# A change to a kernel

A Trainium2 kernel in Tile. Each change is traced through the code before it is run; then its result is given, and at the end why.

## The inputs

From the reference program:

~~~python
D_MODEL = 2048
BATCH = 1
SEQ = 256
DEPTH = 1
POOL_WIDTH = 1024
POOL_GROUPS = 4
POOL_WINDOWS = (2, 4, 8, 16)
POOL_GROUP_DIM = POOL_WIDTH // POOL_GROUPS
CONF_WIDTH = 1024
CONF_KERNEL = 31
SCONV_WIDTH = 1024
SCONV_KERNEL = 3
N_BRANCH = 3
OFF_POOL = POOL_WIDTH
OFF_CONF = OFF_POOL + 2 * CONF_WIDTH
OFF_SCONV = OFF_CONF + 3 * SCONV_WIDTH
D_IN = OFF_SCONV + N_BRANCH * D_MODEL
D_FF = 5504
FFN_KERNEL = 3
EPS = 1e-6
kernel_name = 'hybrid_pool_conformer_shortconv_block'
_drawn_inputs = setup_inputs
def setup_inputs(seed: int = 0) -> dict:
    key = jax.random.key(seed)
    ks = jax.random.split(key, 24)
    L, D = DEPTH, D_MODEL
    nrm = lambda k, shape, fan: jax.random.normal(k, shape, jnp.float32) * (fan ** -0.5)
    gain = lambda k, shape: 1.0 + 0.05 * jax.random.normal(k, shape, jnp.float32)
    small = lambda k, shape: 0.02 * jax.random.normal(k, shape, jnp.float32)
    return {
        'x': jax.random.normal(ks[0], (BATCH, SEQ, D), jnp.float32),
        'norm1_g': gain(ks[1], (L, D)),
        'w_in': nrm(ks[2], (L, D, D_IN), D),
        'gate_b': small(ks[3], (L, N_BRANCH * D)),
        'pool_w': nrm(ks[4], (L, POOL_GROUPS, POOL_GROUP_DIM, POOL_GROUP_DIM), POOL_GROUP_DIM),
        'pool_scale': gain(ks[5], (L, POOL_WIDTH)),
        'pool_proj': nrm(ks[6], (L, POOL_WIDTH, D), POOL_WIDTH),
        'conf_conv_w': nrm(ks[7], (L, CONF_KERNEL, CONF_WIDTH), CONF_KERNEL),
        'conf_conv_b': small(ks[8], (L, CONF_WIDTH)),
        'conf_ln_g': gain(ks[9], (L, CONF_WIDTH)),
        'conf_ln_b': small(ks[10], (L, CONF_WIDTH)),
        'conf_proj': nrm(ks[11], (L, CONF_WIDTH, D), CONF_WIDTH),
        'sconv_w': nrm(ks[12], (L, SCONV_KERNEL, SCONV_WIDTH), SCONV_KERNEL),
        'sconv_proj': nrm(ks[13], (L, SCONV_WIDTH, D), SCONV_WIDTH),
        'w_o': nrm(ks[14], (L, D, D), D),
        'norm2_g': gain(ks[15], (L, D)),
        'ffn_up': nrm(ks[16], (L, D, 2 * D_FF), D),
        'ffn_conv_w': nrm(ks[17], (L, FFN_KERNEL, 2 * D_FF), FFN_KERNEL),
        'ffn_down': nrm(ks[18], (L, D_FF, D), D_FF),
        'final_g': gain(ks[19], (D,)),
    }
def setup_inputs(seed=0):
    import zlib
    import numpy as np
    out = dict(_drawn_inputs(seed))
    spreads = {}
    factors = {'gate_b': 8.0,
     'pool_scale': 2.673,
     'conf_conv_b': 4.905,
     'conf_ln_g': 3.379,
     'conf_ln_b': 8.0,
     'norm2_g': 2.854}
    for name, (base, spread) in spreads.items():
        noise = np.random.default_rng([zlib.crc32(name.encode()), seed]).standard_normal(out[name].shape)
        drawn = base * np.exp(spread * noise) if base else spread * noise
        out[name] = __import__('jax').numpy.asarray(drawn.astype(out[name].dtype))
    for name, factor in factors.items():
        out[name] = (out[name] * factor).astype(out[name].dtype)
    return out
~~~

## The kernel

This version passes the check below.

~~~python
from collections import deque
from contextlib import ExitStack
import numpy as np
import concourse.bass as bass
import concourse.tile as tile
from concourse import mybir
from concourse.masks import make_identity
from concourse._compat import with_exitstack
F32 = mybir.dt.float32
F32R = mybir.dt.float32r
AF = mybir.ActivationFunctionType
ALU = mybir.AluOpType
PSUM = bass.MemoryType.PSUM
P = 128
S = 256
D = 2048
KD = D // P
W = 1024
KW = W // P
FF = 5504
KF = FF // P
EPS = 1e-6
CK = 31
POOL_WINDOWS = (2, 4, 8, 16)
_SIZES = (
    ("g1", KD), ("gate_b", 3 * KD), ("pool_scale", KW), ("conf_w", KW * CK), ("conf_b", KW),
    ("ln_g", KW), ("ln_b", KW), ("sconv_w", KW * 3), ("g2", KD), ("ffn_w", 2 * KF * 3),
)
VOFF, NV = {}, 0
for _n, _s in _SIZES:
    VOFF[_n] = NV
    NV += _s
@with_exitstack
def hybrid_block(ctx: ExitStack, tc, xT, x, vec, w_in, pool_w, pool_p, conf_p, sconv_p, w_o, up, down, fg, out):
    nc = tc.nc
    const = ctx.enter_context(tc.tile_pool(name="const", bufs=1))
    wp = ctx.enter_context(tc.tile_pool(name="wp", bufs=3))
    hp = ctx.enter_context(tc.tile_pool(name="hp", bufs=1))
    psg = ctx.enter_context(tc.tile_pool(name="psg", bufs=3, space=PSUM))
    psm = ctx.enter_context(tc.tile_pool(name="psm", bufs=2, space=PSUM))
    def load_raw(src):
        raw = wp.tile([P, 1024], F32, name="raw", bufs=5)
        n = 1
        for d in src.shape[1:]:
            n *= d
        v = raw[:, 0:n]
        if len(src.shape) == 3:
            v = v.rearrange("p (a b) -> p a b", a=src.shape[1])
        nc.sync.dma_start(v, src)
        return v, n
    def load_w(src, dst=None):
        raw, n = load_raw(src)
        kt = src.shape[1]
        if dst is None:
            wh = wp.tile([P, 1024], F32R, name="wh")
            wl = wp.tile([P, 1024], F32R, name="wl")
            dst = [w[:, 0:n].rearrange("p (a b) -> p a b", a=kt) for w in (wh, wl)]
        nc.scalar.copy(dst[0], raw)
        nc.vector.tensor_sub(dst[1], raw, dst[0].bitcast(F32))
        return dst
    posts = deque()
    background = deque()
    def run_posts():
        while posts:
            posts.popleft()()
    def tick(n=1):
        for _ in range(min(n, len(background))):
            background.popleft()()
    def gemm_t(src, act, nk, kt=4, ticks=0, at=1, before=None):
        ps = psg.tile([P, 2, 512], F32, name="g")
        for i, k0 in enumerate(range(0, nk, kt)):
            n = min(kt, nk - k0)
            if before is not None:
                before(k0, n)
            wh, wl = load_w(src[:, k0:k0 + n, :])
            for kk in range(n):
                for j in range(2):
                    nc.tensor.matmul(ps[:, j, :], lhsT=wh[:, kk, j * P:(j + 1) * P], rhs=act[:, k0 + kk, :],
                                     start=(k0 + kk == 0), stop=False)
            for kk in range(n):
                for j in range(2):
                    nc.tensor.matmul(ps[:, j, 0:S], lhsT=wl[:, kk, j * P:(j + 1) * P], rhs=act[:, k0 + kk, 0:S],
                                     start=False, stop=(k0 + kk == nk - 1))
            if i == at or k0 + n == nk:
                run_posts()
            tick(ticks)
        return ps
    def first_weights(src, n=2):
        return [load_w(src[:, 2 * i:2 * i + 2, :]) for i in range(n)]
    def gemm_n(src, act, nk, kt=2, ahead=(), last=None, finish=None):
        ps = psg.tile([P, 2, 512], F32, name="g")
        def products(ts, k0, wh, wl):
            n = wh.shape[1]
            for kk in range(n):
                k = k0 + kk
                for t in ts:
                    nc.tensor.matmul(ps[:, t, :], lhsT=act[:, k, t * P:(t + 1) * P], rhs=wh[:, kk, :],
                                     start=(k == 0), stop=False)
                    nc.tensor.matmul(ps[:, t, :], lhsT=act[:, k, S + t * P:S + (t + 1) * P], rhs=wh[:, kk, :],
                                     start=False, stop=False)
            for kk in range(n):
                k = k0 + kk
                for t in ts:
                    nc.tensor.matmul(ps[:, t, :], lhsT=act[:, k, t * P:(t + 1) * P], rhs=wl[:, kk, :],
                                     start=False, stop=(k == nk - 1))
        nb = nk - (8 if last is not None else 0)
        for i, k0 in enumerate(range(0, nb, kt)):
            n = min(kt, nb - k0)
            products((0, 1), k0, *(ahead[i] if i < len(ahead) else load_w(src[:, k0:k0 + n, :])))
            if i == 1:
                run_posts()
        if last is not None:
            chunks = [(k0, load_w(src[:, k0:k0 + 2, :], [last[:, o + k0 - nb:o + k0 - nb + 2, :] for o in (0, 8)]))
                      for k0 in range(nb, nk, 2)]
            for t in range(2):
                for k0, w in chunks:
                    products((t,), k0, *w)
                finish(t, ps)
        return ps
    def fold(ps, pool, out=None, scale=None, bufs=2):
        b = pool.tile([P, 2, S], F32, name="fold_b", bufs=2)
        nc.scalar.copy(b, ps[:, :, S:2 * S])
        if out is None:
            out = pool.tile([P, 2, S], F32, name="fold_o", bufs=bufs)
        nc.vector.tensor_add(out, ps[:, :, 0:S], b)
        if scale is not None:
            nc.vector.tensor_mul(out, out, scale.unsqueeze(1).broadcast_to([P, 2, S]))
        return out
    def split(dst, src):
        nc.scalar.copy(dst[:, :, 0:S], src)
        nc.vector.tensor_sub(dst[:, :, S:2 * S], src, dst[:, :, 0:S].bitcast(F32))
    def rstd_of(ss, width, name):
        r = const.tile([P, 2], F32, name=name)
        nc.vector.tensor_scalar(r, ss, 1.0 / width, EPS, op0=ALU.mult, op1=ALU.add)
        nc.gpsimd.tensor_tensor(r, r, neg_half, op=ALU.pow)
        return r
    def spread(col, dst):
        ps = psm.tile([P, 512], F32, name="m")
        bc = const.tile([P, 2, P], F32, name="bc")
        for t in range(2):
            nc.vector.tensor_scalar_mul(bc[:, t, :], ones, col[:, t:t + 1])
        for t in range(2):
            nc.tensor.matmul(ps[:, t * P:(t + 1) * P], lhsT=bc[:, t, :], rhs=ident, start=True, stop=True)
        nc.scalar.copy(dst, ps[:, 0:S])
    hT = hp.tile([P, KD, 2 * S], F32R, name="hT")
    g1 = const.tile([P, KD], F32, name="g1")
    nc.scalar.dma_start(g1, vec[:, 0:KD])
    vecs = const.tile([P, NV], F32, name="vecs")
    def V(name, i, n=1):
        o = VOFF[name] + i
        return vecs[:, o:o + n]
    ident = const.tile([P, P], F32, name="ident")
    make_identity(nc, ident)
    ones = const.tile([P, P], F32, name="ones")
    nc.gpsimd.memset(ones, 1.0)
    neg_half = const.tile([P, 2], F32, name="neg_half")
    nc.gpsimd.memset(neg_half, -0.5)
    rcount = const.tile([P, 2, 16], F32, name="rcount")
    for i in range(16):
        nc.gpsimd.memset(rcount[:, :, i:i + 1], float(np.float32(1.0) / np.float32(i + 1)))
    rstd2 = const.tile([P, S], F32, name="rstd2")
    mix = ctx.enter_context(ExitStack())
    brp = mix.enter_context(tc.tile_pool(name="brp", bufs=1))
    bA = brp.tile([P, KW, 2 * S], F32R, name="bA")
    bB = brp.tile([P, KW, 2 * S], F32R, name="bB")
    bC = brp.tile([P, KW, 2 * S], F32R, name="bC")
    mp = mix.enter_context(tc.tile_pool(name="mp", bufs=1))
    VP = S + CK - 1
    NCW = KW * (VP + S)
    cw = mp.tile([P, KD * 2 * S], F32, name="confwork", tag="M")
    vpad = cw[:, 0:KW * VP].rearrange("p (c s) -> p c s", c=KW)
    acc = cw[:, KW * VP:NCW].rearrange("p (c s) -> p c s", c=KW)
    lnp = mix.enter_context(tc.tile_pool(name="lnp", bufs=1))
    zstack = mix.enter_context(ExitStack())
    zp = zstack.enter_context(tc.tile_pool(name="zp", bufs=2))
    held = {}
    rstd1 = lnp.tile([P, S], F32, name="rstd1")
    rstd1sq = lnp.tile([P, S], F32, name="rstd1sq")
    ss1 = const.tile([P, 2], F32, name="ss1")
    def load_h(k0, n):
        raw, _ = load_raw(xT[:, k0:k0 + n, :])
        for kk in range(n):
            k = k0 + kk
            nc.scalar.activation(hT[:, k, 0:S], raw[:, kk, :], AF.Copy, scale=g1[:, k:k + 1])
            nc.vector.scalar_tensor_tensor(hT[:, k, S:2 * S], raw[:, kk, :], g1[:, k:k + 1], hT[:, k, 0:S].bitcast(F32),
                                           op0=ALU.mult, op1=ALU.subtract)
    def load_x0():
        held["x0"] = x0 = zp.tile([P, 2, D], F32, name="x0", tag="L", bufs=1)
        nc.sync.dma_start(vecs, vec)
        for t in range(2):
            nc.sync.dma_start(x0[:, t, :], x[t * P:(t + 1) * P, :])
    def row_sums(t):
        nc.scalar.activation(bB[:, 0:4, :], held["x0"][:, t, :].rearrange("p (a b) -> p a b", a=4), AF.Square,
                             accum_out=ss1[:, t:t + 1])
    def first_rstd():
        spread(rstd_of(ss1, D, "r1"), rstd1)
        nc.vector.tensor_mul(rstd1sq, rstd1, rstd1)
    def conv_tap(c, j):
        def go():
            src = vpad[:, c, j:j + S]
            w = V("conf_w", c * CK + j)
            if j == 0:
                nc.scalar.activation(acc[:, c, :], src, AF.Identity, bias=V("conf_b", c), scale=w)
            else:
                nc.vector.scalar_tensor_tensor(acc[:, c, :], src, w, acc[:, c, :], op0=ALU.mult, op1=ALU.add)
        return go
    def token_sums(src, dst):
        ps = psm.tile([P, 512], F32, name="m")
        for t in range(2):
            for c in range(KW):
                nc.tensor.matmul(ps[:, t:t + 1], lhsT=src[:, c, t * P:(t + 1) * P], rhs=ones[:, 0:1],
                                 start=(c == 0), stop=(c == KW - 1))
        nc.scalar.copy(dst, ps[:, 0:2])
    ln_sum = const.tile([P, 2], F32, name="ln_sum")
    ln_sq = const.tile([P, 2], F32, name="ln_sq")
    ln_mean = const.tile([P, 2], F32, name="ln_mean")
    ln_row = lnp.tile([P, S], F32, name="ln_row")
    ln_rrow = lnp.tile([P, S], F32, name="ln_rrow")
    def ln_1():
        token_sums(acc, ln_sum)
        nc.vector.tensor_scalar_mul(ln_mean, ln_sum, 1.0 / W)
        spread(ln_mean, ln_row)
    def ln_2(h):
        def go():
            a = acc[:, 4 * h:4 * h + 4, :]
            nc.vector.tensor_sub(a, a, ln_row.unsqueeze(1).broadcast_to([P, 4, S]))
            nc.scalar.activation(vpad[:, 4 * h:4 * h + 4, 0:S], a, AF.Square)
        return go
    def ln_3():
        token_sums(vpad, ln_sq)
        spread(rstd_of(ln_sq, W, "ln_r"), ln_rrow)
    def ln_4(h):
        def go():
            a = acc[:, 4 * h:4 * h + 4, :]
            nc.vector.tensor_mul(a, a, ln_rrow.unsqueeze(1).broadcast_to([P, 4, S]))
        return go
    def ln_5(i):
        def go():
            a = acc[:, 2 * i:2 * i + 2, :]
            sg = lnp.tile([P, 2, S], F32, name="lsig")
            for j in range(2):
                c = 2 * i + j
                nc.scalar.activation(sg[:, j, :], acc[:, c, :], AF.Sigmoid, bias=V("ln_b", c), scale=V("ln_g", c))
                nc.vector.tensor_scalar(acc[:, c, :], acc[:, c, :], V("ln_g", c), V("ln_b", c),
                                        op0=ALU.mult, op1=ALU.add)
            nc.vector.tensor_mul(a, a, sg)
            split(bB[:, 2 * i:2 * i + 2, :], a)
        return go
    OFF_CONF, OFF_SCONV = 4, 12
    def z_group(g, fn, **kw):
        ps = gemm_t(w_in[g], hT, KD, **kw)
        posts.append(lambda: fn(ps))
    def conf_val(ps):
        held["val"] = fold(ps, zp, scale=rstd1)
    def conf_gate(i):
        def go(ps):
            gte = fold(ps, zp, scale=rstd1)
            nc.scalar.activation(gte, gte, AF.Sigmoid)
            nc.vector.tensor_mul(vpad[:, 2 * i:2 * i + 2, CK - 1:VP], held["val"], gte)
            for j in range(CK):
                background.append(conv_tap(2 * i, j))
                background.append(conv_tap(2 * i + 1, j))
        return go
    nc.gpsimd.memset(vpad[:, :, 0:CK - 1], 0.0)
    for i in range(4):
        if i == 0:
            background.extend([lambda: None, load_x0, lambda: None, lambda: None, lambda: None, lambda: None,
                               lambda: row_sums(0), lambda: row_sums(1), first_rstd])
            z_group(OFF_CONF, conf_val, kt=2, ticks=1, before=load_h)
        else:
            z_group(OFF_CONF + i, conf_val, ticks=1)
        z_group(OFF_CONF + 4 + i, conf_gate(i), ticks=1)
    pl = zp.tile([P, KW, 2 * S], F32R, name="pl", tag="L", bufs=1)
    UP = S + 16
    def pool_group(i, win):
        def go(ps):
            u = zp.tile([P, 2, UP], F32, name="u", bufs=1)
            nc.gpsimd.memset(u[:, :, 0:16], 0.0)
            fold(ps, zp, out=u[:, :, 16:UP], scale=rstd1)
            cur, sh = u, 1
            while sh < win:
                nxt = zp.tile([P, 2, UP], F32, name="us", bufs=2)
                nc.vector.tensor_add(nxt[:, :, 2 * sh - 1:UP], cur[:, :, 2 * sh - 1:UP], cur[:, :, sh - 1:UP - sh])
                cur, sh = nxt, 2 * sh
            pooled = zp.tile([P, 2, S], F32, name="fold_o")
            ud = u[:, :, 16:UP]
            nc.vector.scalar_tensor_tensor(pooled, cur[:, :, 16:UP], 1.0 / win, ud, op0=ALU.mult, op1=ALU.subtract)
            n = win - 1
            nc.vector.tensor_mul(pooled[:, :, 0:n], cur[:, :, 16:16 + n], rcount[:, :, 0:n])
            nc.vector.tensor_sub(pooled[:, :, 0:n], pooled[:, :, 0:n], ud[:, :, 0:n])
            split(pl[:, 2 * i:2 * i + 2, :], pooled)
        return go
    for i, win in enumerate(POOL_WINDOWS):
        z_group(i, pool_group(i, win), ticks=1)
    def sconv_c(ps):
        held["c"] = fold(ps, zp)
    def sconv_h(ps):
        pp = zp.tile([P, 2, UP], F32, name="pp", tag="u", bufs=1)[:, :, 0:S + 2]
        hsv = fold(ps, zp)
        nc.gpsimd.memset(pp[:, :, 0:2], 0.0)
        nc.vector.tensor_mul(hsv, hsv, held["c"])
        nc.vector.tensor_mul(pp[:, :, 2:S + 2], hsv, rstd1sq.unsqueeze(1).broadcast_to([P, 2, S]))
        held["pp"] = pp
    def sconv_b(i):
        def go(ps):
            pp = held["pp"]
            bgv = fold(ps, zp, scale=rstd1)
            cv = zp.tile([P, 2, UP], F32, name="cv", tag="us")[:, :, 0:S]
            for j in range(2):
                c = 3 * (2 * i + j)
                nc.scalar.activation(cv[:, j, :], pp[:, j, 0:S], AF.Copy, scale=V("sconv_w", c))
                for q in (1, 2):
                    nc.vector.scalar_tensor_tensor(cv[:, j, :], pp[:, j, q:q + S], V("sconv_w", c + q),
                                                   cv[:, j, :], op0=ALU.mult, op1=ALU.add)
            nc.vector.tensor_mul(cv, cv, bgv)
            split(bC[:, 2 * i:2 * i + 2, :], cv)
        return go
    def pool_mix(g, ps):
        def go():
            b = zp.tile([P, 2, S], F32, name="fold_b")
            for j in range(2):
                sc = V("pool_scale", 2 * g + j)
                nc.scalar.activation(b[:, j, :], ps[:, j, S:2 * S], AF.Copy, scale=sc)
                nc.vector.scalar_tensor_tensor(b[:, j, :], ps[:, j, 0:S], sc, b[:, j, :], op0=ALU.mult, op1=ALU.add)
            split(bA[:, 2 * g:2 * g + 2, :], b)
        return go
    for i in range(4):
        z_group(OFF_SCONV + 4 + i, sconv_c, ticks=1)
        z_group(OFF_SCONV + 8 + i, sconv_h, ticks=1)
        z_group(OFF_SCONV + i, sconv_b(i), ticks=1)
        posts.append(pool_mix(i, gemm_t(pool_w[i], pl[:, 2 * i:2 * i + 2, :], 2)))
    background.append(ln_1)
    background.extend([ln_2(0), ln_2(1), ln_3, ln_4(0), ln_4(1)])
    background.extend(ln_5(i) for i in range(4))
    total = zp.tile([P, KD, S], F32, name="total", tag="L", bufs=1)
    def gate(b, n, ps):
        def go():
            sg = fold(ps, zp, scale=rstd1)
            for j in range(2):
                nc.scalar.activation(sg[:, j, :], sg[:, j, :], AF.Sigmoid, bias=V("gate_b", KD * b + 2 * n + j))
            held["sg"] = sg
        return go
    def add_branch(b, n, ps):
        def go():
            tot = total[:, 2 * n:2 * n + 2, :]
            sg = held["sg"]
            if b == 0:
                fold(ps, zp, out=tot)
                nc.vector.tensor_mul(tot, tot, sg)
            else:
                br = fold(ps, zp)
                nc.vector.tensor_mul(br, br, sg)
                nc.vector.tensor_add(tot, tot, br)
            if b == 1:
                split(held["merged"][:, 2 * n:2 * n + 2, :], tot)
        return go
    def branch(b, n, proj, act, ticks=0):
        posts.append(gate(b, n, gemm_t(w_in[24 + 8 * b + n], hT, KD, ticks=ticks)))
        posts.append(add_branch(b, n, gemm_t(proj[n], act, KW, ticks=ticks)))
    for n in range(8):
        branch(0, n, pool_p, bA, 2)
        branch(2, n, sconv_p, bC, 2)
    tick(len(background))
    held["merged"] = merged = mp.tile([P, KD, 2 * S], F32R, name="merged", tag="M")
    for n in range(8):
        branch(1, n, conf_p, bB)
    ahead = first_weights(w_o[0])
    run_posts()
    zstack.close()
    xp = ctx.enter_context(tc.tile_pool(name="x1", bufs=1, side="right"))
    x1 = xp.tile([P, 2, D], F32, name="x1")
    nc.sync.dma_start(x1, x.rearrange("(t p) d -> p t d", p=P))
    scratch = xp.tile([P, 512], F32, name="scratch")
    ss2 = const.tile([P, 2, 4], F32, name="ss2")
    sst = const.tile([P, 2], F32, name="sst")
    def residual(ps, xs, ss):
        nc.vector.tensor_add(xs, ps, xs)
        nc.scalar.activation(scratch, xs, AF.Square, accum_out=ss)
    h2 = hp.tile([P, KD, 2 * S], F32R, name="hT")
    def norm_chunk(n, ps):
        def go():
            for t in range(2):
                residual(ps[:, t, :], x1[:, t, 512 * n:512 * n + 512], ss2[:, t, n:n + 1])
            for q in range(2):
                pt = psm.tile([P, 512], F32, name="m")
                for r in range(2):
                    k = 4 * n + 2 * q + r
                    for t in range(2):
                        nc.tensor.transpose(pt[:, r * S + t * P:r * S + (t + 1) * P], x1[:, t, k * P:(k + 1) * P], ident)
                for r in range(2):
                    k = 4 * n + 2 * q + r
                    v = pt[:, r * S:(r + 1) * S]
                    nc.scalar.activation(h2[:, k, 0:S], v, AF.Copy, scale=V("g2", k))
                    nc.vector.scalar_tensor_tensor(h2[:, k, S:2 * S], v, V("g2", k), h2[:, k, 0:S].bitcast(F32),
                                                   op0=ALU.mult, op1=ALU.subtract)
        return go
    def second_rstd():
        nc.vector.reduce_sum(sst, ss2, axis=mybir.AxisListType.X)
        spread(rstd_of(sst, D, "r2"), rstd2)
    for n in range(4):
        posts.append(norm_chunk(n, gemm_n(w_o[n], merged, KD, ahead=ahead)))
        ahead = ()
    mix.close()
    fpool = ctx.enter_context(tc.tile_pool(name="fp", bufs=1))
    fa = fpool.tile([P, KF, 2 * S], F32R, name="fa")
    background.extend([lambda: None, lambda: None, second_rstd])
    with tc.tile_pool(name="up", bufs=2) as upp:
        def up_group(j, ps):
            def go():
                sp = upp.tile([P, 2, S + 2], F32, name="sp")
                nc.gpsimd.memset(sp[:, :, 0:2], 0.0)
                fold(ps, upp, out=sp[:, :, 2:S + 2], scale=rstd2)
                cv = upp.tile([P, 2, S], F32, name="cv")
                for h in range(2):
                    c = 3 * (h * KF + j)
                    nc.scalar.activation(cv[:, h, :], sp[:, h, 0:S], AF.Copy, scale=V("ffn_w", c))
                    for q in (1, 2):
                        nc.vector.scalar_tensor_tensor(cv[:, h, :], sp[:, h, q:q + S], V("ffn_w", c + q), cv[:, h, :],
                                                       op0=ALU.mult, op1=ALU.add)
                nc.scalar.activation(cv[:, 0, :], cv[:, 0, :], AF.Silu)
                nc.vector.tensor_mul(cv[:, 0, :], cv[:, 0, :], cv[:, 1, :])
                split(fa[:, j:j + 1, :], cv[:, 0:1, :])
            return go
        for j in range(KF):
            posts.append(up_group(j, gemm_t(up[j], h2, KD, at=0 if j == 0 else 1, ticks=1)))
        ahead = first_weights(down[0])
        run_posts()
    ss3 = const.tile([P, 2, 4], F32, name="ss3")
    part = const.tile([P, 2], F32, name="part")
    fin = ctx.enter_context(tc.tile_pool(name="fin", bufs=1))
    fgb = fin.tile([P, D], F32, name="fgb")
    nc.sync.dma_start(fgb, fg.broadcast_to([P, D]))
    ov = out.rearrange("(t p) d -> p t d", p=P)
    def take(n, ps):
        def go():
            for t in range(2):
                residual(ps[:, t, :], x1[:, t, 512 * n:512 * n + 512], ss3[:, t, n:n + 1])
            xs = x1[:, :, 512 * n:512 * n + 512]
            nc.vector.tensor_mul(xs, xs, fgb[:, 512 * n:512 * n + 512].unsqueeze(1).broadcast_to([P, 2, 512]))
            if n == 2:
                nc.vector.reduce_sum(part, ss3[:, :, 0:3], axis=mybir.AxisListType.X)
                nc.vector.tensor_scalar(part, part, 1.0 / D, EPS, op0=ALU.mult, op1=ALU.add)
        return go
    def finish(t, ps):
        r = const.tile([P, 1], F32, name=f"r3{t}")
        residual(ps[:, t, :], x1[:, t, 1536:D], ss3[:, t, 3:4])
        nc.vector.tensor_scalar(r, ss3[:, t, 3:4], 1.0 / D, part[:, t:t + 1], op0=ALU.mult, op1=ALU.add)
        nc.gpsimd.tensor_tensor(r, r, neg_half[:, 0:1], op=ALU.pow)
        nc.scalar.activation(x1[:, t, 0:768], x1[:, t, 0:768], AF.Copy, scale=r)
        nc.scalar.dma_start(ov[:, t, 0:768], x1[:, t, 0:768])
        nc.vector.tensor_scalar_mul(x1[:, t, 768:1536], x1[:, t, 768:1536], r)
        nc.sync.dma_start(ov[:, t, 768:1536], x1[:, t, 768:1536])
        nc.vector.scalar_tensor_tensor(x1[:, t, 1536:D], x1[:, t, 1536:D], r, fgb[:, 1536:D], op0=ALU.mult, op1=ALU.mult)
        nc.sync.dma_start(ov[:, t, 1536:D], x1[:, t, 1536:D])
    for n in range(3):
        posts.append(take(n, gemm_n(down[n], fa, KF, ahead=ahead)))
        ahead = ()
    room = hp.tile([P, 16, 512], F32R, name="hT")
    gemm_n(down[3], fa, KF, last=room, finish=finish)
def _tiles(w, width):
    k, n = w.shape
    return np.ascontiguousarray(w.reshape(k // P, P, n // width, width).transpose(2, 1, 0, 3))
def _cols(v):
    v = v.reshape(-1, v.shape[-1])
    r, c = v.shape
    return v.reshape(r, c // P, P).transpose(2, 1, 0).reshape(P, -1)
def kernel(**inputs):
    import concourse.bacc as _bacc
    import concourse.tile as _tile
    from concourse.bass_utils import run_bass_kernel_spmd as _run
    a = {k: np.asarray(v) for k, v in inputs.items()}
    x = np.ascontiguousarray(a["x"][0])
    up = a["ffn_up"][0].reshape(D, 2, KF, P).transpose(0, 2, 1, 3).reshape(D, 2 * FF)
    arrays = {
        "xT": np.ascontiguousarray(x.T.reshape(KD, P, S).transpose(1, 0, 2)),
        "x": x,
        "vec": np.ascontiguousarray(np.concatenate([_cols(v) for v in (
            a["norm1_g"][0], a["gate_b"][0], a["pool_scale"][0], a["conf_conv_w"][0], a["conf_conv_b"][0],
            a["conf_ln_g"][0], a["conf_ln_b"][0], a["sconv_w"][0], a["norm2_g"][0], a["ffn_conv_w"][0])], axis=1)),
        "w_in": _tiles(a["w_in"][0], 256),
        "pool_w": np.ascontiguousarray(a["pool_w"][0].reshape(4, 2, P, 256).transpose(0, 2, 1, 3)),
        "pool_p": _tiles(a["pool_proj"][0], 256),
        "conf_p": _tiles(a["conf_proj"][0], 256),
        "sconv_p": _tiles(a["sconv_proj"][0], 256),
        "w_o": _tiles(a["w_o"][0], 512),
        "up": _tiles(up, 256),
        "down": _tiles(a["ffn_down"][0], 512),
        "fg": np.ascontiguousarray(a["final_g"].reshape(1, D)),
    }
    nc = _bacc.Bacc("TRN2", target_bir_lowering=False, num_devices=1)
    args = [nc.dram_tensor(f"in_{k}", v.shape, mybir.dt.from_np(v.dtype), kind="ExternalInput").ap() for k, v in arrays.items()]
    args.append(nc.dram_tensor("out_0", (S, D), F32, kind="ExternalOutput").ap())
    with _tile.TileContext(nc) as tc:
        hybrid_block(tc, *args)
    r = _run(nc, [{f"in_{k}": v for k, v in arrays.items()}], core_ids=[0])
    return r.results[0]["out_0"].reshape(1, S, D)
~~~

## The check

Each version is built for the chip and then run in the instruction-level simulator with its race detector on. The run must end, and the outputs must be finite and agree with the reference within bounds. A version can fail by a data race, a semaphore race, a deadlock, NaN or inf, wrong values, a read of memory that it has not written, or a refusal by the build. The simulator fills memory that was never written with NaN and refuses most reads of bytes that still belong to an earlier tile. Tile gives a tile its slot at its first write; tiles of one tag take their slots in the order in which the code first writes them, while other ready work may be reordered; a deadlock over slots is found when the kernel is built.

## Change 1, to the kernel above

~~~diff
--- before.py
+++ after.py
@@ -1,3 +1,4 @@
+import math
 from collections import deque
 from contextlib import ExitStack
 import numpy as np
@@ -38,15 +39,14 @@
     hp = ctx.enter_context(tc.tile_pool(name="hp", bufs=1))
     psg = ctx.enter_context(tc.tile_pool(name="psg", bufs=3, space=PSUM))
     psm = ctx.enter_context(tc.tile_pool(name="psm", bufs=2, space=PSUM))
+    held = {}
     def load_raw(src):
         raw = wp.tile([P, 1024], F32, name="raw", bufs=5)
-        n = 1
-        for d in src.shape[1:]:
-            n *= d
+        n = math.prod(src.shape[1:])
         v = raw[:, 0:n]
         if len(src.shape) == 3:
             v = v.rearrange("p (a b) -> p a b", a=src.shape[1])
-        nc.sync.dma_start(v, src)
+        held["load"] = nc.sync.dma_start(v, src).ins
         return v, n
     def load_w(src, dst=None):
         raw, n = load_raw(src)
@@ -56,20 +56,26 @@
             wl = wp.tile([P, 1024], F32R, name="wl")
             dst = [w[:, 0:n].rearrange("p (a b) -> p a b", a=kt) for w in (wh, wl)]
         nc.scalar.copy(dst[0], raw)
-        nc.vector.tensor_sub(dst[1], raw, dst[0].bitcast(F32))
+        held["split"] = nc.vector.tensor_sub(dst[1], raw, dst[0].bitcast(F32)).ins
         return dst
     posts = deque()
     background = deque()
+    due = [0]
     def run_posts():
         while posts:
             posts.popleft()()
-    def tick(n=1):
-        for _ in range(min(n, len(background))):
-            background.popleft()()
-    def gemm_t(src, act, nk, kt=4, ticks=0, at=1, before=None):
+    def pause(n):
+        return [lambda: None] * n
+    def tick(n):
+        due[0] += n if background else -due[0]
+        while due[0] >= 1 and background:
+            due[0] -= 1
+            with tc.issue_after(held["split"]):
+                background.popleft()()
+    def gemm_t(src, act, nk, ticks=0, at=1, cuts=None, before=None):
         ps = psg.tile([P, 2, 512], F32, name="g")
-        for i, k0 in enumerate(range(0, nk, kt)):
-            n = min(kt, nk - k0)
+        cuts = cuts or [(k0, min(4, nk - k0)) for k0 in range(0, nk, 4)]
+        for i, (k0, n) in enumerate(cuts):
             if before is not None:
                 before(k0, n)
             wh, wl = load_w(src[:, k0:k0 + n, :])
@@ -81,27 +87,31 @@
                 for j in range(2):
                     nc.tensor.matmul(ps[:, j, 0:S], lhsT=wl[:, kk, j * P:(j + 1) * P], rhs=act[:, k0 + kk, 0:S],
                                      start=False, stop=(k0 + kk == nk - 1))
-            if i == at or k0 + n == nk:
+            tick(ticks)
+            if at is not None and i == min(at, len(cuts) - 1):
                 run_posts()
-            tick(ticks)
         return ps
     def first_weights(src, n=2):
         return [load_w(src[:, 2 * i:2 * i + 2, :]) for i in range(n)]
     def gemm_n(src, act, nk, kt=2, ahead=(), last=None, finish=None):
-        ps = psg.tile([P, 2, 512], F32, name="g")
+        if last is None:
+            ps = psg.tile([P, 2, 512], F32, name="g")
+            out = [ps[:, t, :] for t in range(2)]
+        else:
+            out = [psm.tile([P, 512], F32, name="m") for t in range(2)]
         def products(ts, k0, wh, wl):
             n = wh.shape[1]
             for kk in range(n):
                 k = k0 + kk
                 for t in ts:
-                    nc.tensor.matmul(ps[:, t, :], lhsT=act[:, k, t * P:(t + 1) * P], rhs=wh[:, kk, :],
+                    nc.tensor.matmul(out[t], lhsT=act[:, k, t * P:(t + 1) * P], rhs=wh[:, kk, :],
                                      start=(k == 0), stop=False)
-                    nc.tensor.matmul(ps[:, t, :], lhsT=act[:, k, S + t * P:S + (t + 1) * P], rhs=wh[:, kk, :],
+                    nc.tensor.matmul(out[t], lhsT=act[:, k, S + t * P:S + (t + 1) * P], rhs=wh[:, kk, :],
                                      start=False, stop=False)
             for kk in range(n):
                 k = k0 + kk
                 for t in ts:
-                    nc.tensor.matmul(ps[:, t, :], lhsT=act[:, k, t * P:(t + 1) * P], rhs=wl[:, kk, :],
+                    nc.tensor.matmul(out[t], lhsT=act[:, k, t * P:(t + 1) * P], rhs=wl[:, kk, :],
                                      start=False, stop=(k == nk - 1))
         nb = nk - (8 if last is not None else 0)
         for i, k0 in enumerate(range(0, nb, kt)):
@@ -115,8 +125,8 @@
             for t in range(2):
                 for k0, w in chunks:
                     products((t,), k0, *w)
-                finish(t, ps)
-        return ps
+                finish(t, out[t])
+        return out
     def fold(ps, pool, out=None, scale=None, bufs=2):
         b = pool.tile([P, 2, S], F32, name="fold_b", bufs=2)
         nc.scalar.copy(b, ps[:, :, S:2 * S])
@@ -153,6 +163,8 @@
     make_identity(nc, ident)
     ones = const.tile([P, P], F32, name="ones")
     nc.gpsimd.memset(ones, 1.0)
+    warm = const.tile([P, 1], F32, name="warm")
+    nc.scalar.activation(warm, ones[:, 0:1], AF.Sigmoid)
     neg_half = const.tile([P, 2], F32, name="neg_half")
     nc.gpsimd.memset(neg_half, -0.5)
     rcount = const.tile([P, 2, 16], F32, name="rcount")
@@ -173,10 +185,10 @@
     lnp = mix.enter_context(tc.tile_pool(name="lnp", bufs=1))
     zstack = mix.enter_context(ExitStack())
     zp = zstack.enter_context(tc.tile_pool(name="zp", bufs=2))
-    held = {}
     rstd1 = lnp.tile([P, S], F32, name="rstd1")
     rstd1sq = lnp.tile([P, S], F32, name="rstd1sq")
-    ss1 = const.tile([P, 2], F32, name="ss1")
+    ss1 = const.tile([P, 2, 2], F32, name="ss1")
+    sst1 = const.tile([P, 2], F32, name="sst1")
     def load_h(k0, n):
         raw, _ = load_raw(xT[:, k0:k0 + n, :])
         for kk in range(n):
@@ -184,16 +196,18 @@
             nc.scalar.activation(hT[:, k, 0:S], raw[:, kk, :], AF.Copy, scale=g1[:, k:k + 1])
             nc.vector.scalar_tensor_tensor(hT[:, k, S:2 * S], raw[:, kk, :], g1[:, k:k + 1], hT[:, k, 0:S].bitcast(F32),
                                            op0=ALU.mult, op1=ALU.subtract)
-    def load_x0():
-        held["x0"] = x0 = zp.tile([P, 2, D], F32, name="x0", tag="L", bufs=1)
-        nc.sync.dma_start(vecs, vec)
-        for t in range(2):
-            nc.sync.dma_start(x0[:, t, :], x[t * P:(t + 1) * P, :])
-    def row_sums(t):
-        nc.scalar.activation(bB[:, 0:4, :], held["x0"][:, t, :].rearrange("p (a b) -> p a b", a=4), AF.Square,
-                             accum_out=ss1[:, t:t + 1])
+    def row_sums(i):
+        t, h = divmod(i, 2)
+        raw, _ = load_raw(x[t * P:(t + 1) * P, 1024 * h:1024 * (h + 1)])
+        nc.scalar.activation(bB[:, 0:2, :], raw.rearrange("p (a b) -> p a b", a=2), AF.Square, accum_out=ss1[:, t, h:h + 1])
+    def load_vecs():
+        with tc.issue_after(held["load"]):
+            nc.sync.dma_start(vecs, vec)
+    def mean_squares():
+        nc.vector.reduce_sum(sst1, ss1, axis=mybir.AxisListType.X)
+        held["r1"] = rstd_of(sst1, D, "r1")
     def first_rstd():
-        spread(rstd_of(ss1, D, "r1"), rstd1)
+        spread(held["r1"], rstd1)
         nc.vector.tensor_mul(rstd1sq, rstd1, rstd1)
     def conv_tap(c, j):
         def go():
@@ -204,22 +218,18 @@
             else:
                 nc.vector.scalar_tensor_tensor(acc[:, c, :], src, w, acc[:, c, :], op0=ALU.mult, op1=ALU.add)
         return go
-    def token_sums(src, dst):
-        ps = psm.tile([P, 512], F32, name="m")
-        for t in range(2):
-            for c in range(KW):
-                nc.tensor.matmul(ps[:, t:t + 1], lhsT=src[:, c, t * P:(t + 1) * P], rhs=ones[:, 0:1],
-                                 start=(c == 0), stop=(c == KW - 1))
-        nc.scalar.copy(dst, ps[:, 0:2])
-    ln_sum = const.tile([P, 2], F32, name="ln_sum")
-    ln_sq = const.tile([P, 2], F32, name="ln_sq")
-    ln_mean = const.tile([P, 2], F32, name="ln_mean")
     ln_row = lnp.tile([P, S], F32, name="ln_row")
     ln_rrow = lnp.tile([P, S], F32, name="ln_rrow")
+    def channel_sum(src):
+        for h in (4, 2, 1):
+            nc.gpsimd.tensor_add(vpad[:, 0:h, 0:S], src[:, 0:h, :], src[:, h:2 * h, :])
+            src = vpad[:, :, 0:S]
+    def token_row(dst):
+        ps = psm.tile([P, 512], F32, name="m")
+        nc.tensor.matmul(ps[:, 0:S], lhsT=ones, rhs=vpad[:, 0, 0:S], start=True, stop=True)
+        nc.scalar.activation(dst, ps[:, 0:S], AF.Copy, scale=1.0 / W)
     def ln_1():
-        token_sums(acc, ln_sum)
-        nc.vector.tensor_scalar_mul(ln_mean, ln_sum, 1.0 / W)
-        spread(ln_mean, ln_row)
+        channel_sum(acc)
     def ln_2(h):
         def go():
             a = acc[:, 4 * h:4 * h + 4, :]
@@ -227,8 +237,14 @@
             nc.scalar.activation(vpad[:, 4 * h:4 * h + 4, 0:S], a, AF.Square)
         return go
     def ln_3():
-        token_sums(vpad, ln_sq)
-        spread(rstd_of(ln_sq, W, "ln_r"), ln_rrow)
+        channel_sum(vpad[:, :, 0:S])
+    def ln_mean_squares():
+        ps = psm.tile([P, 512], F32, name="m")
+        for t in range(2):
+            nc.tensor.matmul(ps[:, t:t + 1], lhsT=vpad[:, 0, t * P:(t + 1) * P], rhs=ones[:, 0:1], start=True, stop=True)
+        held["ln_r"] = rstd_of(ps[:, 0:2], W, "ln_r")
+    def ln_rstd():
+        spread(held["ln_r"], ln_rrow)
     def ln_4(h):
         def go():
             a = acc[:, 4 * h:4 * h + 4, :]
@@ -262,14 +278,15 @@
                 background.append(conv_tap(2 * i + 1, j))
         return go
     nc.gpsimd.memset(vpad[:, :, 0:CK - 1], 0.0)
-    for i in range(4):
-        if i == 0:
-            background.extend([lambda: None, load_x0, lambda: None, lambda: None, lambda: None, lambda: None,
-                               lambda: row_sums(0), lambda: row_sums(1), first_rstd])
-            z_group(OFF_CONF, conf_val, kt=2, ticks=1, before=load_h)
-        else:
-            z_group(OFF_CONF + i, conf_val, ticks=1)
-        z_group(OFF_CONF + 4 + i, conf_gate(i), ticks=1)
+    z_group(OFF_CONF, conf_val, before=load_h, cuts=[(0, 1), (1, 1), *((k, 2) for k in range(2, KD, 2))])
+    background.extend([*pause(1), lambda: row_sums(0), lambda: row_sums(1), lambda: row_sums(2)])
+    z_group(OFF_CONF + 4, conf_gate(0), ticks=1, at=None)
+    background.extend([lambda: row_sums(3), load_vecs, mean_squares, first_rstd])
+    z_group(OFF_CONF + 1, conf_val, ticks=1, at=3)
+    z_group(OFF_CONF + 5, conf_gate(1), ticks=1.5)
+    for i in (2, 3):
+        z_group(OFF_CONF + i, conf_val, ticks=1.5)
+        z_group(OFF_CONF + 4 + i, conf_gate(i), ticks=1.5)
     pl = zp.tile([P, KW, 2 * S], F32R, name="pl", tag="L", bufs=1)
     UP = S + 16
     def pool_group(i, win):
@@ -291,7 +308,7 @@
             split(pl[:, 2 * i:2 * i + 2, :], pooled)
         return go
     for i, win in enumerate(POOL_WINDOWS):
-        z_group(i, pool_group(i, win), ticks=1)
+        z_group(i, pool_group(i, win))
     def sconv_c(ps):
         held["c"] = fold(ps, zp)
     def sconv_h(ps):
@@ -325,13 +342,14 @@
             split(bA[:, 2 * g:2 * g + 2, :], b)
         return go
     for i in range(4):
-        z_group(OFF_SCONV + 4 + i, sconv_c, ticks=1)
-        z_group(OFF_SCONV + 8 + i, sconv_h, ticks=1)
-        z_group(OFF_SCONV + i, sconv_b(i), ticks=1)
-        posts.append(pool_mix(i, gemm_t(pool_w[i], pl[:, 2 * i:2 * i + 2, :], 2)))
-    background.append(ln_1)
-    background.extend([ln_2(0), ln_2(1), ln_3, ln_4(0), ln_4(1)])
-    background.extend(ln_5(i) for i in range(4))
+        z_group(OFF_SCONV + 4 + i, sconv_c, ticks=1.5)
+        z_group(OFF_SCONV + 8 + i, sconv_h, ticks=1.5)
+        z_group(OFF_SCONV + i, sconv_b(i), ticks=1.5)
+        posts.append(pool_mix(i, gemm_t(pool_w[i], pl[:, 2 * i:2 * i + 2, :], 2, at=None)))
+    background.extend([ln_1, *pause(6), lambda: token_row(ln_row), *pause(1), ln_2(0), *pause(1), ln_2(1), *pause(1),
+                       ln_3, *pause(6), ln_mean_squares, *pause(1), ln_rstd, *pause(1), ln_4(0), *pause(1), ln_4(1)])
+    for i in range(4):
+        background.extend([*pause(1), ln_5(i)])
     total = zp.tile([P, KD, S], F32, name="total", tag="L", bufs=1)
     def gate(b, n, ps):
         def go():
@@ -380,7 +398,7 @@
     def norm_chunk(n, ps):
         def go():
             for t in range(2):
-                residual(ps[:, t, :], x1[:, t, 512 * n:512 * n + 512], ss2[:, t, n:n + 1])
+                residual(ps[t], x1[:, t, 512 * n:512 * n + 512], ss2[:, t, n:n + 1])
             for q in range(2):
                 pt = psm.tile([P, 512], F32, name="m")
                 for r in range(2):
@@ -394,16 +412,18 @@
                     nc.vector.scalar_tensor_tensor(h2[:, k, S:2 * S], v, V("g2", k), h2[:, k, 0:S].bitcast(F32),
                                                    op0=ALU.mult, op1=ALU.subtract)
         return go
+    def second_mean_squares():
+        nc.vector.reduce_sum(sst, ss2, axis=mybir.AxisListType.X)
+        held["r2"] = rstd_of(sst, D, "r2")
     def second_rstd():
-        nc.vector.reduce_sum(sst, ss2, axis=mybir.AxisListType.X)
-        spread(rstd_of(sst, D, "r2"), rstd2)
+        spread(held["r2"], rstd2)
     for n in range(4):
         posts.append(norm_chunk(n, gemm_n(w_o[n], merged, KD, ahead=ahead)))
         ahead = ()
     mix.close()
     fpool = ctx.enter_context(tc.tile_pool(name="fp", bufs=1))
     fa = fpool.tile([P, KF, 2 * S], F32R, name="fa")
-    background.extend([lambda: None, lambda: None, second_rstd])
+    background.extend([*pause(1), second_mean_squares, second_rstd])
     with tc.tile_pool(name="up", bufs=2) as upp:
         def up_group(j, ps):
             def go():
@@ -434,7 +454,7 @@
     def take(n, ps):
         def go():
             for t in range(2):
-                residual(ps[:, t, :], x1[:, t, 512 * n:512 * n + 512], ss3[:, t, n:n + 1])
+                residual(ps[t], x1[:, t, 512 * n:512 * n + 512], ss3[:, t, n:n + 1])
             xs = x1[:, :, 512 * n:512 * n + 512]
             nc.vector.tensor_mul(xs, xs, fgb[:, 512 * n:512 * n + 512].unsqueeze(1).broadcast_to([P, 2, 512]))
             if n == 2:
@@ -443,7 +463,7 @@
         return go
     def finish(t, ps):
         r = const.tile([P, 1], F32, name=f"r3{t}")
-        residual(ps[:, t, :], x1[:, t, 1536:D], ss3[:, t, 3:4])
+        residual(ps, x1[:, t, 1536:D], ss3[:, t, 3:4])
         nc.vector.tensor_scalar(r, ss3[:, t, 3:4], 1.0 / D, part[:, t:t + 1], op0=ALU.mult, op1=ALU.add)
         nc.gpsimd.tensor_tensor(r, r, neg_half[:, 0:1], op=ALU.pow)
         nc.scalar.activation(x1[:, t, 0:768], x1[:, t, 0:768], AF.Copy, scale=r)
~~~

### Trace

1. Hunks in order.
- `math` import; `held` moves to the top.
- `load_raw` uses `math.prod` and stores `held["load"]`; `load_w` stores `held["split"]`.
- `tick` accumulates in `due` and wraps each job in `tc.issue_after(held["split"])`.
- `gemm_t` takes `cuts`, ticks before posts, and runs posts once, or never with `at=None`.
- `gemm_n` with `last` writes two "m" tiles of `psm` and returns a list.
- `warm` is a new Sigmoid activation.
- `x0` goes: `row_sums(i)` loads quarters through "raw"; `ss1` is [P,2,2]; `load_vecs`, `mean_squares` and `first_rstd` are separate.
- Layer norm: `channel_sum` on gpsimd, then `token_row`, `ln_mean_squares`, `ln_rstd`.
- The schedules of the conf, pool and sconv groups and the background list change.
- `norm_chunk`, `take` and `finish` take `ps[t]` or `ps`; `second_mean_squares` is split off.

2. Is every name set before its first read? `held = {}` precedes `load_raw`. The first tick that pops a job is in group OFF_CONF+4, after many `load_w` calls, so `held["split"]` exists. Group 0 calls `tick(0)` with an empty deque: `due[0] += -0`. `held["load"]` is set by the same group's weight load before `load_vecs` reads it. The list named `out` in `gemm_n` is local there, so `ov = out.rearrange` still sees the DRAM argument. No caller passes `kt` to `gemm_t` any more.

3. First conf group: cuts (0,1), (1,1), then (2,2) to (14,2), seven of them: 1+1+14 = 16 k tiles. `before(k0, n)` writes `hT` for exactly those k before their matmuls. With n=1, raw holds 256 columns and the rearrange has a=1, legal. `start` is true at k=0 only, `stop` at k=15.

4. Is `rstd1` written before its first reader? Group OFF_CONF+4 has four cuts at ticks=1: pause, row_sums 0, 1, 2; `at=None` runs no post. Group OFF_CONF+1 has four cuts: row_sums(3), `load_vecs`, `mean_squares`, `first_rstd`. At i=3, `tick` runs first and then `run_posts`, since at=min(3,3). So `conf_val` of group 0 and `conf_gate(0)` are emitted after the `rstd1` write, and the conv taps they append come after the load of `vecs`. Had posts come before the tick, `rstd1` would be read before it is written; the line `tick(ticks)` above the `if at is not None` closes it.

5. PSUM slots with postponed posts: "g" has three. At the first matmul of OFF_CONF+1, two posts hold tiles (groups 0 and 4), so this takes the third. At i=3 both are read; OFF_CONF+5 then takes group 0's slot with its readers already in the code. In the sconv loop, the pool gemm starts with only `sconv_b` pending; the next z group starts with `sconv_b` and `pool_mix` pending, and again takes the third slot. Branch(0,0) after i=3 is the same case. The projection gemm has two cuts, min(1,1)=1, so it runs the gate post. No tile needs a slot whose release lies later in the code.

6. Could data be consumed before a postponed post writes it? `pool_group(3)` runs at cut 1 of the first sconv group, before `gemm_t(pool_w[0])`. `sconv_b(3)` and `pool_mix(3)` run at cut 1 of the first gate group, before `pool_p` reads `bA` and `sconv_p` reads `bC`. `held["c"]`, `held["pp"]` and `held["val"]` are consumed before being replaced: c is posted in the h group, h in the b group, b in the next c group.

7. Row sums: `x[t*P:(t+1)*P, 1024*h:...]` is [128,1024], raw is viewed as [P,2,512], matching `bB[:, 0:2, :]`. Four accumulators fill all four entries of `ss1` before `reduce_sum` in `mean_squares`. `bB` is scratch here, and `ln_5` overwrites it all later. Tag "L" stays at 16 KiB through `pl` and `total`, so space does not grow.

8. Does `issue_after` make a cycle? Each edge goes from a new Vector instruction to a split emitted earlier. That split waits for raw data and a wl slot, freed by matmuls emitted earlier still, whose g slots are covered by step 5. All edges point back in code order. The nested block in `load_vecs` binds a sync DMA to an earlier sync DMA.

9. Count of background work. Taps are 8*31 = 248 and the tail list is 27+8 = 35 entries. Ticks remove 6 per conf group over five groups (30), 72 in sconv, up to 192 in the branches: 294 against 283. In any case `tick(len(background))` adds the whole length and drains the deque before `merged` reuses tag "M" and before `conf_p` reads `bB`. A leftover `due` is cleared by the `tick(0)` calls of branch 1, the deque being empty.

10. Layer norm. FIFO order places `ln_1` after every tap, so overwriting `vpad` loses nothing. `channel_sum(acc)`: h=4 writes vpad[0:4]=acc[0:4]+acc[4:8]; h=2 and h=1 fold in place with identical output and first input. All is SBUF F32 on gpsimd, legal, and each core stays in its own partitions. `token_row`: ones[P,P] transposed times vpad[:,0] gives the partition sum on every row, times 1/W: the mean. It is listed before `ln_2(0)`, which overwrites `vpad`. After both squares `ln_3` sums them in place.

11. `ln_mean_squares` writes columns 0 and 1 of one bank with `start=True` each. The PSUM page of the Trainium skill says first_mm clears bits, not data, and neither column accumulates again, so column 0 survives. `rstd_of` reads that PSUM on Vector with one tensor input, legal, and writes SBUF before gpsimd's pow. `spread` then gives `ln_rrow` before `ln_4`.

12. The second norm: due is 0 at up[0]. i=0 pops only the pause, then runs `norm_chunk(3)`; i=1 reads the complete `ss2`; i=2 writes `rstd2`; `up_group(0)` runs at i=1 of up[1]. The chunk k=12..15 of `h2` is written at i=0 and read at i=3.

13. Last gemm: psg 3*2 banks plus psm 2 is 8, unchanged. Two "m" tiles are live at once, and the only post inside, `take(2)`, uses no psm; `finish` allocates none. nb=35; k=0 starts both tiles and k=42 stops each. Tile 0 is read while TensorE writes tile 1 in another bank. The [P,512] operands match `x1` slices in `residual`, and the lists from `gemm_n` are indexed `ps[t]`.

14. `warm` reads `ones` after its memset and is never read; Sigmoid on [P,1] is legal.

15. Weighing: no fault found. The riskiest access is the read of `rstd1` by the postponed `conf_val`, closed by `tick(ticks)` standing before `run_posts()` with `at=3`; next is the third "g" slot under `at=None`. What remains is unseen builder behaviour around nested `issue_after`. The forecast is that the version passes.

Verdict before the run: it passes the check (chance of passing: 88 in 100).

### Result

The version passed the check.

## Why change 1 passed

A near version read memory that it had not written, or went out of bounds:

~~~text
RuntimeError: Attempt to read data for sbuf tensor ss2_6537 (id: 966) accessed memory that's partially uninitialized
~~~

From that version to this one:

~~~diff
--- before.py
+++ after.py
@@ -68,5 +68,5 @@
         return [lambda: None] * n
     def tick(n):
-        due[0] += n
+        due[0] += n if background else -due[0]
         while due[0] >= 1 and background:
             due[0] -= 1
~~~

The fragile place is the start of the up projection. `second_mean_squares` reads all of `ss2`, but `norm_chunk(3)`, which writes column 3, is still in `posts` when `up[0]` begins. In `gemm_t`, `tick(ticks)` stands before `run_posts()`, so the first tick may pop only the one `pause` entry.

The loop over branches 0 and 2 threatens that. The background jobs are 248 taps plus 35 entries, 283. The conf, sconv and branch ticks add 30 + 72 + 192 = 294. With `due[0] += n` alone, 11 units stay in `due`. At `up[0]`, i=0, it becomes 12, and the pause, `second_mean_squares` and `second_rstd` all run before `norm_chunk(3)`. That matches the message, which names `ss2` as partially uninitialized: columns 0 to 2 are written, column 3 is not.

In the passing version, `due[0] += n if background else -due[0]` zeroes the credit at the first tick that finds the deque empty. At `up[0]`, `due` is 1, the pause goes, `at=0` runs the post, and i=1 reads a complete `ss2`.

The deciding rule is from the code: a reader must be emitted after its writer. The message confirms the refused read.

The trace in hindsight. The forecast was right. Step 12 decided it: "i=0 pops only the pause, then runs `norm_chunk(3)`". It rests on step 9, whose 294 against 283 recounts correctly. Step 9 credits the clearing to the branch-1 `tick(0)` calls; that would suffice, though in the loop over branches 0 and 2 the 92nd of 96 ticks, in the last branch 2 call, already finds the deque empty. Step 15 ranked `rstd1` as riskiest, while the near version broke at `ss2`. The result settles the doubt over nested `issue_after` for the build and simulator; a chip was not run.

To carry over. Where a change lets a job queue carry credit between calls, total the credit against the jobs, and check that surplus left by an empty queue cannot release a later reader before the postponed job that writes its data.
